# A change to a kernel

A Trainium2 kernel in raw Bass. Each change is traced through the code before it is run; then its result is given, and at the end why.

## The inputs

From the reference program:

~~~python
D_MODEL = 1024
BATCH = 1
SEQ = 512
DEPTH = 2
CTX_LEN = 256
GRID_W = 64
N_EVEN = (DEPTH + 1) // 2
N_ODD = DEPTH // 2
EPS = 1e-6
N_MOD = 6
D_FF = 4 * D_MODEL
C_HYENA = D_MODEL // 2
HYENA_ORDER = 2
HYENA_SHORT_W = 3
N_BANDS = 16
FILTER_EMB = 1 + 2 * N_BANDS
FILTER_HIDDEN = 64
DECAY_MIN = math.log(100.0) / 1.5
DECAY_MAX = math.log(100.0) / 0.3
DIFF_HEAD_DIM = 64
DIFF_V_DIM = 2 * DIFF_HEAD_DIM
DIFF_HEADS = (D_MODEL // 2) // DIFF_V_DIM
C_DIFF = DIFF_HEADS * DIFF_V_DIM
QK_WIDTH = DIFF_HEADS * 2 * DIFF_HEAD_DIM
HY_WIDTH = 3 * C_HYENA
D_EVEN_IN = HY_WIDTH + 2 * QK_WIDTH + C_DIFF
EVEN_SPLITS = (HY_WIDTH, HY_WIDTH + QK_WIDTH, HY_WIDTH + 2 * QK_WIDTH)
KV_START = HY_WIDTH + QK_WIDTH
ROPE_AXIS = DIFF_HEAD_DIM // 2
ROPE_BASE = 10000.0
Q_BLOCK = 128
D_RNN = 1280
RG_BLOCKS = 16
RG_BS = D_RNN // RG_BLOCKS
RG_CONV_W = 4
RG_CONV_LEFT = 2
RG_C = 8.0
kernel_name = 'hybrid_hyena_diffattn_rglru_dit'
~~~

The reference program's inputs, by name, type and shape:

~~~text
x: float32 [1, 512, 1024]
c: float32 [1, 1024]
ctx: float32 [1, 256, 1024]
c_ctx: float32 [1024]
ada_w: float32 [2, 1024, 6144]
ada_b: float32 [2, 6144]
norm1_g: float32 [2, 1024]
norm2_g: float32 [2, 1024]
mlp_w1: float32 [2, 1024, 4096]
mlp_w2: float32 [2, 4096, 1024]
final_g: float32 [1024]
ev_w_in: float32 [1, 1024, 3072]
ev_w_out: float32 [1, 1024, 1024]
hy_short_w: float32 [1, 3, 1536]
hy_short_b: float32 [1, 1536]
hy_f_w1: float32 [1, 33, 64]
hy_f_b1: float32 [1, 64]
hy_f_w2: float32 [1, 64, 64]
hy_f_b2: float32 [1, 64]
hy_f_w3: float32 [1, 64, 2048]
hy_f_b3: float32 [1, 2048]
hy_f_freq: float32 [1, 64]
hy_f_decay: float32 [1, 2, 2, 512]
hy_bias: float32 [1, 2, 512]
df_lq1: float32 [1, 64]
df_lk1: float32 [1, 64]
df_lq2: float32 [1, 64]
df_lk2: float32 [1, 64]
df_subln_g: float32 [1, 128]
od_w_in: float32 [1, 1024, 2560]
od_w_out: float32 [1, 1280, 1024]
rg_conv_w: float32 [1, 4, 1280]
rg_conv_b: float32 [1, 1280]
rg_wa: float32 [1, 2, 16, 80, 80]
rg_ba: float32 [1, 2, 1280]
rg_wx: float32 [1, 2, 16, 80, 80]
rg_bx: float32 [1, 2, 1280]
rg_lam: float32 [1, 2, 1280]
~~~

## The kernel

This version passes the check below. Parts that the changes do not touch are left out, as marked.

~~~python
import math
from contextlib import ExitStack
import numpy as np
import concourse.bass as bass
from concourse import mybir
F32 = mybir.dt.float32
F32R = mybir.dt.float32r
ALU = mybir.AluOpType
ACT = mybir.ActivationFunctionType
AX = mybir.AxisListType
P = 128
D = 1024
KT = D // P
LAT, CTX = 512, 256
TOK = LAT + CTX
TT = TOK // P
LT, CT = LAT // P, CTX // P
EPS = 1e-6
CH = 512
CHT = CH // P
HEADS = 4
HD = 64
DFF = 4096
DR = 1280
RT = DR // P
RB = 80
NCHUNK = 4
WCOLS = 256
RING = 4
LAM_INIT = 0.8 - 0.6 * math.exp(-0.3 * 0)
ADA_BLOCKS = 6 * D // WCOLS
# ... lines 32 to 42 left out
U_MLP0 = U_EVOUT + 8
U_ODIN = U_MLP0 + 64
# ... lines 45 to 50 stand in the diff
for _name, _n, _by in (("xt", KT, "a"), ("khat", 24, "a"), ("hyv", 4, "d"), ("v", 4, "a"), ("hyx", 8, "d"), ("qk", 8, "a"),
                       ("inv0", 4, "d"), ("inv1", 4, "d"), ("wout", KT, "d"),
                       ("mlp0", 0, "")):
    TILES[_name] = len(_order)
# ... lines 55 to 57 left out
    TILES[_name] = len(_order)
# ... lines 59 to 70 left out
FREED = []
# ... lines 72 to 81 left out
COL = {}
# ... lines 83 to 87 left out
CHUNK_T = 5
RECTS = []
PAIRS = []
for _b in range(8):
    _cuts = sorted({RB * _b, RB * (_b + 1)} | {128 * k for k in range(6) if RB * _b < 128 * k < RB * (_b + 1)})
    _parts = list(zip(_cuts[:-1], _cuts[1:]))
    for _r in _parts:
        for _c in _parts:
            RECTS.append((_b, _r[0], _r[1], _c[0], _c[1]))
            _pair = (_c[0] // 128, _r[0] // 128)
            if _pair not in PAIRS:
# ... lines 99 to 104 stand in the diff
    for n in (LAT, CTX):
# ... lines 106 to 130 left out
def backbone(nc, A, out):
    C = {n: A[n] for n in A if n.startswith("k_")}
    with ExitStack() as ctx:
        def sb(name, shape, at=ctx, dt=F32):
            return at.enter_context(nc.sbuf_tensor(name, shape, dt))
        def sem(name):
            return ctx.enter_context(nc.semaphore(name))
        XT = sb("XT", [P, KT, TOK])
        ring = sb("ring", [P, RING, KT * WCOLS])
        ident = sb("ident", [P, P])
        ones = sb("ones", [P, P])
# ... lines 142 to 145 left out
        rs = sb("rs", [P, TOK])
        tmpA = sb("tmpA", [P, 2, TOK])
# ... lines 148 to 153 stand in the diff
        with ExitStack() as s:
# ... lines 155 to 166 left out
            decay = sb("decay", [P, 2048], s)
# ... lines 168 to 174 stand in the diff
            with ExitStack() as s2:
# ... lines 176 to 179 left out
        with ExitStack() as s:
            vt = sb("vt", [P, TT, CH], s)
            qk = sb("qk", [P, 8, TOK], s)
# ... lines 183 to 190 left out
            with ExitStack() as s2:
                osb = sb("osb", [P, HEADS, TOK], s2)
                E = sb("E", [P, 4, TOK], s2)
                Am = sb("Am", [P, 2, TOK], s2)
                aT = sb("aT", [P, TT, TOK], s2)
                mx = sb("mx", [P, 48], s2)
# ... lines 197 to 199 left out
        with ExitStack() as s:
            sb("keep_vt", [P, TT, CH], s)
            con_lat = sb("con_lat", [P, 2, LT, LAT], s)
            con_ctx = sb("con_ctx", [P, 2, CT, CTX], s)
            KR = 2
            kring = sb("kring", [P, KR, 2, CH], s)
            pt = sb("pt", [P, 4, CH], s)
            sb("keep_osb", [P, HEADS, TOK], s)
            Y = sb("Y", [P, 2, TT, CH], s)
            Z = sb("Z", [P, 4, TOK], s)
            x12 = sb("x12", [P, 8, TOK], s)
        with ExitStack() as s:
            mixr = sb("mixr", [P, 2, KT, TOK], s, F32R)
            sb("keep_osb2", [P, HEADS, TOK], s)
            ws_o = sb("ws_o", [P, 2, 2, KT * P], s, F32R)
        with ExitStack() as s:
# ... lines 216 to 218 left out
            araw = sb("araw", [P, KT * WCOLS], s)
            aacc1 = sb("aacc1", [P, 2, WCOLS], s)
        with ExitStack() as s:
            gel = sb("gel", [P, RT, LAT], s)
            xc = sb("xc", [P, RT, TOK], s)
# ... lines 224 to 227 left out
                WG = sb("WG", [P, 2, 2, NP_, P], s2)
                Rg = sb("Rg", [P, CHUNK_T, TOK], s2)
                Ig = sb("Ig", [P, CHUNK_T, TOK], s2)
                Tg = sb("Tg", [P, CHUNK_T, TOK], s2)
                a2 = tmpA
                hs = sb("hs", [P, CHUNK_T, LAT], s2)
                hctx = sb("hctx", [P, CTX], s2)
# ... lines 235 to 247 left out
        ring2 = ring
        def unit_ws(u):
            for first, w in ((U_MLP1, ws_m), (U_ODOUT, ws_g), (U_ODIN, ws_d), (U_MLP0, ws_m), (U_EVOUT, ws_o),
                             (U_EVIN, ws_e)):
# ... lines 252 to 257 stand in the diff
        wl_ready = sem("wl_ready")
        ada_used = [sem("ada_used_dve"), sem("ada_used_pe")]
        ada_in = sem("ada_in")
        ada_sum = sem("ada_sum")
        arow_full = sem("arow_full")
        arow_ready = sem("arow_ready")
        arow_turned = sem("arow_turned")
# ... lines 265 to 270 left out
        ld_x12 = sem("ld_x12")
# ... lines 272 to 276 left out
        acc_full = sem("acc_full")
        acc_free = {"a": sem("acc_free_act"), "d": sem("acc_free_dve")}
# ... lines 279 to 289 left out
        ada_full = sem("ada_full")
# ... lines 291 to 316 left out
        s_full = sem("s_full")
        nmx_ready = sem("nmx_ready")
        exp_done = sem("exp_done")
        a_ready = sem("a_ready")
        at_full = sem("at_full")
        at_ready = sem("at_ready")
        o_full = sem("o_full")
        o_copied = sem("o_copied")
        osq_ready = sem("osq_ready")
        oss_full = sem("oss_full")
        oms_ready = sem("oms_ready")
        orms_ready = sem("orms_ready")
        on_ready = sem("on_ready")
        o_ready = sem("o_ready")
# ... lines 331 to 334 left out
        h_ready = sem("h_ready")
# ... lines 336 to 341 stand in the diff
        sig_ready = sem("sig_ready")
        tg_ready = sem("tg_ready")
        a_gate = sem("a_gate")
        bsq_ready = sem("bsq_ready")
        b_root = sem("b_root")
        hh_ready = sem("hh_ready")
        yo_ready = sem("yo_ready")
# ... lines 349 to 353 left out
        dve_chain = sem("dve_chain")
        ot_sent = [sem(f"ot_sent{i}") for i in range(2)]
        def col(name, m=0):
            i, at, _ = COL[name]
            return cols[:, i, at + m:at + m + 1]
        def colrange(name, a, n):
            i, at, _ = COL[name]
            return cols[:, i, at + a:at + a + n]
        def lat_ctx(both):
            return ((0, 0, LAT), (1, LAT, TOK)) if both else ((0, 0, LAT),)
        block = ctx.enter_context(nc.Block())
        @block.sync
        def _(sp):
# ... lines 367 to 408 left out
            sp.wait_ge(acc_full, TILES["hyv"])
            for i in range(KS):
                sp.wait_ge(kst_out[i], 16 * len(range(i, 24, KS)))
# ... lines 412 to 414 left out
            for j in range(12):
                load_block(B_EVIN + j, view(A["ev_w_in"][0], EVIN_COLS[j] * WCOLS))
                if j >= 6 and j % 2 == 0:
# ... lines 418 to 428 stand in the diff
                if n >= KR:
                    sp.wait_ge(y_ready, n - KR + 1)
                sp.dma_start(kring[:, n % KR, :, :], khat[n // TT, n % TT]).then_inc(k_in[n % KR], 16)
            for j in range(4):
                load_block(B_EVOUT + j, view(A["ev_w_out"][0], j * WCOLS))
# ... lines 434 to 472 stand in the diff
            for t in range(LT):
# ... lines 474 to 478 left out
        def _(pe):
            def claim(n, i=None, per=0):
                if n >= 2:
                    by, k = FREED[n - 2]
                    pe.wait_ge(acc_free[by], k if i is None else i * per + k)
# ... lines 484 to 528 left out
            def ada_pair(x):
                b = 2 * x + 1
                arrived(b)
                if x >= 1:
                    pe.wait_ge(arow_ready, x)
                for k in range(KT):
                    last = pe.matmul(M[0:2, 2, 0:WCOLS], silu_c[:, k, :], ring[:, b % RING, k * WCOLS:(k + 1) * WCOLS],
                                     start=(k == 0), stop=(k == KT - 1))
                last.then_inc(ada_used[1], 1)
            def ada_finish(x):
                pe.wait_ge(arow_ready, x + 1)
                for m in range(2):
                    at = 4 * (2 * x + 1) + 2 * m
                    last = pe.transpose(M[:, 3, at:at + 2], arow[0:2, m * P:(m + 1) * P], ident[0:2, 0:2])
                last.then_inc(arow_turned, 1)
                pe.wait_ge(ada_sum, x + 1)
                ada_columns(2 * x, aacc0).then_inc(ada_full, 1)
# ... lines 546 to 548 left out
            kn = TILES["khat"]
# ... lines 550 to 556 stand in the diff
                        c0 = (2 * o + f) * CH
# ... lines 558 to 564 stand in the diff
                        for part, src in ((0, hsum), (1, hdif)):
                            claim(kn)
                            for t in range(nt):
# ... lines 568 to 573 stand in the diff
                pe.wait_ge(sq_added, KT * norms[0])
                for _, a, z in lat_ctx(both):
                    last = pe.matmul(Mf[:, a:z], ones[:, :], rs[:, a:z], start=True, stop=True)
# ... lines 577 to 623 left out
            def flip(u):
                h, t = units[u]
                pe.wait_ge(a_ready, u + 1)
                if u >= 1:
                    pe.wait_ge(at_ready, u)
                for k in range(0 if t < LT else LT, TT):
                    last = pe.transpose(Mf[:, 1024 + k * P:1024 + (k + 1) * P], Am[:, u % 2, k * P:(k + 1) * P], ident[:, :])
                last.then_inc(at_full, 1)
            def values(h):
# ... lines 633 to 639 stand in the diff
                for k in range(LT, TT):
# ... lines 641 to 646 stand in the diff
                if u >= 1:
# ... lines 648 to 660 stand in the diff
                pe.wait_ge(vt_ready, TT * (2 * o + 1))
# ... lines 662 to 685 left out
            for j in range(KT):
# ... lines 687 to 689 left out
                project(n, U_EVOUT + j, mixr, ready=(mix_lo, lambda k: k + 1) if j == 0 else None
                        ).then_inc(acc_full, 1)
            def mlp(u0, n0, layer, both):
                h0 = 32 * layer
                ada = 0
                with pe.Fori(0, NCHUNK) as i:
                    for j in range(16):
                        split(u0 + j, i, 16)
# ... lines 698 to 704 stand in the diff
            def mlp_ready(n):
# ... lines 706 to 711 left out
            for j in range(2 * RT):
# ... lines 713 to 715 left out
                project(n, U_ODIN + j, xo, both=(j >= RT), ready=(hl_ready, lambda k: 2 * KT + k + 1) if j == 0 else None
                        ).then_inc(acc_full, 1)
# ... lines 718 to 724 stand in the diff
                        for g in range(2):
                            claim(n)
                            for x, p in enumerate(mine):
                                for _, a, z in lat_ctx(True):
# ... lines 729 to 731 left out
                            last.then_inc(acc_full, 1)
# ... lines 733 to 751 left out
        def _(act):
            chain = [0]
            def link(ins):
                chain[0] += 1
                ins.then_inc(act_chain, 1)
                act.wait_ge(act_chain, chain[0])
            def full(n, i=None, per=0):
                act.wait_ge(acc_full, n + 1 if i is None else i * per + n + 1)
# ... lines 760 to 773 left out
            def hi_unit(u, i=None, per=0):
# ... lines 775 to 779 left out
                if u >= 2:
                    old = UNIT_TILE[u - 2] + 1
                    act.wait_ge(acc_full, old if i is None else i * 16 + old)
                act.activation(w[:, u % 2, 0, 0:kt * P].rearrange("p (k n) -> p k n", k=kt), raw, ACT.Copy
                               ).then_inc(wh_ready, 1)
            kn = 0
            for o in range(2):
                for t in range(TT):
                    u = o * TT + t
                    act.wait_ge(sp_ready, 1)
                    if u >= 1:
# ... lines 791 to 800 stand in the diff
                    if kn >= KS:
                        act.wait_ge(kst_out[kn % KS], 16 * (kn // KS))
                    act.activation(kst[:, kn % KS, :], acc[:, n % 2, 0:CH], ACT.Copy,
# ... lines 804 to 809 stand in the diff
                shift = 24 * which
                for k in range(KT):
# ... lines 812 to 815 left out
                    act.activation(tmpA[:, k % 2, 0:w], XT[:, k, 0:w], ACT.Square).then_inc(sq_ready, 1)
                act.wait_ge(ms_ready, i + 1)
                act.activation(rs[:, 0:w], rs[:, 0:w], ACT.Sqrt).then_inc(rms_ready, 1)
# ... lines 819 to 867 left out
            def exps(u):
                for j in range(2):
# ... lines 870 to 872 left out
                    if g >= 4:
                        act.wait_ge(a_ready, (g - 4) // 2 + 1)
                    act.activation(E[:, g % 4, a:TOK], acc[:, j, a:TOK], ACT.Exp, bias=nmx[:, g:g + 1],
                                   scale=HD ** -0.5, accum_out=sm[:, g:g + 1]).then_inc(exp_done, 1)
            def take_turned(u):
# ... lines 878 to 880 left out
                if t == 0 and h >= 1:
# ... lines 882 to 887 stand in the diff
                if u >= 1:
                    take_turned(u - 1)
                    if (u - 1) % TT == TT - 1:
# ... lines 891 to 910 stand in the diff
                hi_unit(U_EVOUT + j)
            def mlp(n0, r0, both):
                w = TOK if both else LAT
                u0 = U_MLP0 if both else U_MLP1
                with act.Fori(0, NCHUNK) as i:
                    hi_unit(u0, i)
                    hi_unit(u0 + 1, i)
                    for j in range(8):
                        full(n0 + j, i, 16)
                        if j >= 2:
                            act.wait_ge(h2_ready, i * 8 + r0 + j - 1)
# ... lines 922 to 936 left out
            for j in range(2 * RT):
                n = TILES["g"] + j
                full(n)
                if j < RT:
                    act.activation(gel[:, j, :], acc[:, n % 2, 0:LAT], ACT.Gelu_apprx_tanh
                                   ).then_inc(acc_free["a"], 1)
                else:
                    act.activation(xc[:, j - RT, :], acc[:, n % 2, 0:TOK], ACT.Identity,
                                   scale=col("conv_w", RT + j), bias=col("conv_b", j - RT)).then_inc(u_mid, 1)
# ... lines 946 to 980 stand in the diff
                hi_unit(U_ODOUT + j)
            act.wait_ge(acc_free["d"], FREED[TILES["odout"] + KT - 1][1])
            normalise(3, xm, 1, 1, both=False)
            mlp(TILES["mlp1"], 32, False)
            act.wait_ge(acc_free["d"], FREED[TILES["out"] - 1][1])
# ... lines 986 to 995 left out
        def _(dve):
            chain = [0]
            def link(ins):
                chain[0] += 1
                ins.then_inc(dve_chain, 1)
                dve.wait_ge(dve_chain, chain[0])
            def full(n, i=None, per=0):
                dve.wait_ge(acc_full, n + 1 if i is None else i * per + n + 1)
# ... lines 1004 to 1028 left out
            dve.scalar_tensor_tensor(spl[:, 0, :], lam, -1.0, lam, ALU.mult, ALU.max).then_inc(sp_in, 1)
# ... lines 1030 to 1035 left out
            for m in range(19, 0, -2):
                link(dve.tensor_tensor(spl[:, 3, :], spl[:, 3, :], spl[:, 2, :], ALU.mult))
                link(dve.tensor_scalar(spl[:, 3, :], spl[:, 3, :], 1.0 / m, None, ALU.add))
# ... lines 1039 to 1047 stand in the diff
                link(dve.tensor_reduce(lams[:, i:i + 1], lamt[:, 2 * i, :], AX.X, ALU.add))
            dve.sem_inc(lam_arg, 1)
# ... lines 1050 to 1052 left out
            dve.tensor_scalar(lams[:, 3:4], col("subln"), 1.0 - LAM_INIT, None, ALU.mult).then_inc(sp_ready, 1)
            def modulation(l):
                src = M[:, 3, 0:96].rearrange("p (m c) -> p m c", c=2)
# ... lines 1056 to 1063 left out
            def ada_products(w, dst, step, then):
                for k in range(KT):
                    for c in range(2):
                        src = w[:, k * WCOLS:(k + 1) * WCOLS]
                        if k == 0:
                            last = dve.tensor_scalar(dst[:, c, :], src, silu_c[:, k, c:c + 1], None, ALU.mult)
                        else:
                            last = dve.scalar_tensor_tensor(dst[:, c, :], src, silu_c[:, k, c:c + 1], dst[:, c, :],
                                                            ALU.mult, ALU.add)
                    if k < KT - 1:
                        step(last, k)
                last.then_inc(then, 1)
            dve.wait_ge(silu_ready, 1)
# ... lines 1077 to 1089 stand in the diff
                    dve.wait_ge(h_env, u + 1)
                    if t == 0 and o == 1:
                        dve.wait_ge(acc_full, TILES["khat"] + 12)
                    dve.tensor_tensor(he[:, 0, :, :], M[:, 0:2, :], env[:, 0, :, :], ALU.mult).then_inc(h_used, 1)
                    dve.wait_ge(h_used, u + 1)
                    if t in (0, LT):
                        link(dve.memset(he[0:1, 0, 1, :], 0.0))
                        link(dve.tensor_tensor(he[0:1, 0, 0, :], he[0:1, 0, 0, :], hyb[0:1, o * CH:(o + 1) * CH],
                                               ALU.add))
# ... lines 1099 to 1104 stand in the diff
                for k in range(KT):
                    dve.wait_ge(sq_ready, i * KT + k + 1)
                    if k == 0:
                        dve.tensor_copy(rs[:, 0:w], tmpA[:, 0, 0:w]).then_inc(sq_added, 1)
                    else:
                        dve.wait_ge(sq_added, i * KT + k)
                        dve.tensor_tensor(rs[:, 0:w], rs[:, 0:w], tmpA[:, k % 2, 0:w], ALU.add).then_inc(sq_added, 1)
                dve.wait_ge(ss_full, i + 1)
                dve.tensor_scalar(rs[:, 0:w], Mf[:, 0:w], 1.0 / D, EPS, ALU.mult, ALU.add).then_inc(ms_ready, 1)
# ... lines 1114 to 1133 left out
            def taps(n, dst, mid, name, tiles, j, left, width):
# ... lines 1135 to 1137 left out
                for x, (tap, a, z) in enumerate(todo):
                    d = tap - left
                    lo, hi = (a - d, z) if d < 0 else (a, z - d)
                    ins = dve.scalar_tensor_tensor(dst[:, lo:hi], acc[:, n % 2, lo + d:hi + d],
# ... lines 1142 to 1144 left out
                    else:
                        ins.then_inc(acc_free["d"], 1)
# ... lines 1147 to 1150 left out
            for j in range(8):
                dve.wait_ge(swap_full, j + 1)
                if j >= 1:
                    dve.wait_ge(rope_done, j)
# ... lines 1155 to 1160 stand in the diff
                for j in range(2):
# ... lines 1162 to 1169 left out
                link(dve.tensor_scalar(E[:, g + 1, a:TOK], E[:, g + 1, a:TOK], rec[:, 2 * u + 1:2 * u + 2],
                                       lams[:, 2:3], ALU.mult, ALU.mult))
                if u >= 2:
# ... lines 1173 to 1187 stand in the diff
                    dve.wait_ge(fwd_full, g + 1)
                    dve.wait_ge(k_in[g % KR], 16 * (g // KR + 1))
                    if f == 0 and o == 1:
                        dve.wait_ge(acc_full, TILES["inv0"] + 4)
# ... lines 1192 to 1214 left out
            def mlp(n0, layer, both):
# ... lines 1216 to 1218 left out
                with dve.Fori(0, NCHUNK) as i:
                    dve.wait_ge(acc_free["d"], i * 8 + k)
                    ada = 0
                    for j in range(16):
# ... lines 1223 to 1237 left out
                        if layer == 0 and j in ADA_AFTER:
# ... lines 1239 to 1249 left out
                            dve.sem_inc(ada_used[0], 1)
# ... lines 1251 to 1257 left out
            dve.wait_ge(ada1_summed, ADA_BLOCKS)
            modulation(1)
            dve.wait_ge(mod_ready, 2)
# ... lines 1261 to 1297 stand in the diff
            mlp(TILES["mlp1"], 1, False)
            normalise(4, 1, 0, both=False, final=True)
        @block.gpsimd
        def _(pool):
            def lo_unit(u, i=None):
                _, raw = unit_raw(u)
# ... lines 1304 to 1309 left out
            def lo_stream(i, dst, both=True):
                w = TOK if both else LAT
                for k in range(KT):
                    pool.wait_ge(hi_ready, i * KT + k + 1)
# ... lines 1314 to 1324 stand in the diff
            for j in range(2, 24):
                lo_unit(U_EVIN + j)
            for k in range(KT):
                pool.wait_ge(mix_hi, k + 1)
                src = Z[:, k, :] if k < 4 else osb[:, k - 4, :]
                pool.tensor_tensor(mixr[:, 1, k, :], src, mixr[:, 0, k, :].bitcast(F32), ALU.subtract
                                   ).then_inc(mix_lo, 1)
# ... lines 1332 to 1340 stand in the diff
            for j in range(2, 2 * RT):
                lo_unit(U_ODIN + j)
            for k in range(RT):
# ... lines 1344 to 1366 left out
~~~

## The check

Each version is built for the chip and then run in the instruction-level simulator with its race detector on. The run must end, and the outputs must be finite and agree with the reference within bounds. A version can fail by a data race, a semaphore race, a deadlock, NaN or inf, wrong values, a read of memory that it has not written, or a refusal by the build. The simulator fills memory that was never written with NaN and refuses most reads of bytes that still belong to an earlier tile.

## Change 1, to the kernel above

~~~diff
--- before.py
+++ after.py
@@ -45,6 +45,7 @@
 U_ODOUT = U_ODIN + 20
 U_MLP1 = U_ODOUT + 8
 ADA_PER_CHUNK = ADA_BLOCKS // NCHUNK
+ADA_LOAD = (1, 4, 6, 8, 12, 14)
 ADA_AFTER = (1, 3, 5, 9, 11, 13)
 TILES = {}
 _order = []
@@ -99,6 +100,8 @@
                 PAIRS.append(_pair)
 PAIRS.sort()
 NP_ = len(PAIRS)
+GATE_TILES = [(ch, d, m) for ch in range(2) for d in range(2) for m in range(CHUNK_T)]
+GROUPS = [GATE_TILES[a:a + n] for q in range(4) for a, n in ((5 * q, 3), (5 * q + 3, 2))]
 def constants():
     out = {}
     feats = []
@@ -148,6 +151,7 @@
         tmpB = sb("tmpB", [P, 2, TOK])
         lams = sb("lams", [P, 4])
         spl = sb("spl", [P, 8, 20])
+        gbias = sb("gbias", [P, 2, 20])
         acc = ctx.enter_context(nc.psum_tensor("acc", [P, 2, 1024], F32))
         M = ctx.enter_context(nc.psum_tensor("M", [P, 4, 512], F32))
         Mf = M[:, :, :].rearrange("p a b -> p (a b)")
@@ -168,7 +172,8 @@
             hyb = sb("hyb", [1, 1024], s)
             env = sb("env", [P, 1, 2, CH], s)
             he = sb("he", [P, 1, 2, CH], s)
-            KS = 6
+            KS = 4
+            env0 = sb("env0", [P, NP_ * P], s)
             kst = sb("kst", [P, KS, CH], s)
             aacc0 = sb("aacc0", [P, 2, WCOLS], s)
             arow = sb("arow", [2, WCOLS], s)
@@ -252,6 +257,7 @@
                 if u >= first:
                     return w
         khat = nc.dram_tensor("khat", (2, TT, P, 2, CH), F32, kind="Internal").ap()
+        wgd = nc.dram_tensor("wgd", (2, P, 2, 2, NP_, P), F32, kind="Internal").ap()
         x12d = nc.dram_tensor("x12d", (8, P, TOK), F32, kind="Internal").ap()
         w_in = [sem(f"w_in{i}") for i in range(RING)]
         wh_ready = sem("wh_ready")
@@ -336,6 +342,7 @@
         g_ready = sem("g_ready")
         ld_wg = sem("ld_wg")
         wg_zero = sem("wg_zero")
+        wg_built = sem("wg_built")
         sp_exp = sem("sp_exp")
         sp_ready = sem("sp_ready")
         sp_in = sem("sp_in")
@@ -418,11 +425,11 @@
                     for x in range(4 * (j // 2 - 3), 4 * (j // 2 - 3) + 4) if j <= 8 else ():
                         sp.wait_ge(acc_free["d"], FREED[TILES["hyx"] + x][1])
                         sp.dma_start(x12d[x], stg[:, x % 4, :]).then_inc(x_out[x % 4], 16)
-            sp.wait_ge(o_ready, HEADS)
-            sp.wait_ge(o_full, HEADS)
             for i in range(4):
                 sp.wait_ge(x_out[i], 32)
+            sp.wait_ge(acc_full, TILES["qk"] + 8)
             sp.dma_start(x12[:, :, :], x12d.rearrange("c p n -> p c n")).then_inc(ld_x12, 16)
+            sp.wait_ge(o_full, HEADS)
             sp.dma_start(con_lat[:, :, :, :], C["k_con_lat"].rearrange("s k p n -> p s k n")).then_inc(ld_con, 16)
             sp.dma_start(con_ctx[:, :, :, :], C["k_con_ctx"].rearrange("s k p n -> p s k n")).then_inc(ld_con, 16)
             for n in range(2 * TT):
@@ -434,39 +441,23 @@
             def mlp_stream(b0, layer):
                 if layer:
                     sp.wait_ge(wl_ready, U_MLP1)
-                adas = A["ada_w"][1].rearrange("(k p) (c n) -> c p k n", p=P, n=WCOLS)
                 w1, w2 = A["mlp_w1"][layer], A["mlp_w2"][layer]
                 w1c = w1.rearrange("(k p) (c n) -> c p k n", p=P, n=WCOLS)
                 w2c = w2.rearrange("(c k p) n -> c p k n", p=P, k=KT)
                 with sp.Fori(0, NCHUNK) as i:
                     for j in range(4):
                         load_block(b0 + j, w1c[bass.ds(i * 4 + j, 1)].rearrange("c p k n -> p (c k) n"), i, 16)
-                        if layer == 0 and j < 3:
-                            ada_block(adas, i, j)
                     for j in range(4):
                         src = w2c[bass.ds(i, 1)].rearrange("c p k n -> p (c k) n")[:, :, j * WCOLS:(j + 1) * WCOLS]
                         load_block(b0 + 4 + j, src, i, 16)
-                        if layer == 0 and j < 3:
-                            ada_block(adas, i, 3 + j)
-            def ada_block(adas, i, x):
-                sp.wait_ge(ada_used[0], i * ADA_PER_CHUNK + ADA_BLOCKS // 2 + x)
-                sp.dma_start(araw[:, :].rearrange("p (k n) -> p k n", k=KT),
-                             adas[bass.ds(i * ADA_PER_CHUNK + x, 1)].rearrange("c p k n -> p (c k) n")
-                             ).then_inc(ada_in, 16)
             sp.wait_ge(acc_full, TILES["wout"] + KT)
             mlp_stream(B_MLP0, 0)
             for j in range(10):
                 load_block(B_ODIN + j, view(A["od_w_in"][0], j * WCOLS))
             for ch in range(2):
-                sp.wait_ge(wg_zero, 1)
-                if ch:
-                    sp.wait_ge(acc_full, TILES["gates"] + 20)
-                for g, w in enumerate((A["rg_wa"], A["rg_wx"])):
-                    for b, r0, r1, c0, c1 in RECTS:
-                        p = PAIRS.index((c0 // P, r0 // P))
-                        src = w[0, :, 8 * ch + b, r0 - RB * b:r1 - RB * b, c0 - RB * b:c1 - RB * b]
-                        dst = WG[r0 % P:r0 % P + r1 - r0, :, g, p, c0 % P:c0 % P + c1 - c0]
-                        sp.dma_start(dst, src.rearrange("d r c -> r d c")).then_inc(ld_wg, 16)
+                sp.wait_ge(wg_built, 16 * (2 + 4 * len(RECTS)))
+                sp.wait_ge(acc_full, TILES["gates"] + 20 * ch)
+                sp.dma_start(WG[:, :, :, :, :], wgd[ch]).then_inc(ld_wg, 16)
             for j in range(8):
                 load_block(B_ODOUT + j, view(A["od_w_out"][0], j * P, P, 0, RT))
             mlp_stream(B_MLP1, 1)
@@ -550,7 +541,6 @@
             for o in range(2):
                 for t in range(TT):
                     u = o * TT + t
-                    ada_pair(u)
                     if u >= 1:
                         pe.wait_ge(h_used, u)
                     for f in range(2):
@@ -558,7 +548,6 @@
                         last = pe.matmul(M[:, f, :], h2aug[:, t * P:(t + 1) * P], w3b[:, c0:c0 + CH],
                                          start=True, stop=True)
                     last.then_inc(h_mm, 1)
-                    ada_finish(u)
                 pe.wait_ge(h_sumdif, (o + 1) * TT)
                 for tab, nt, t0 in ((fil_lat, LT, 0), (fil_ctx, CT, LT)):
                     for m in range(nt):
@@ -568,6 +557,10 @@
                                 last = pe.matmul(acc[:, kn % 2, 0:CH], tab[:, part, t, m * P:(m + 1) * P],
                                                  src[:, t0 + t, :], start=(t == 0), stop=(t == nt - 1))
                             last.then_inc(acc_full, 1)
+                            if part == 0:
+                                ada_pair((kn - TILES["khat"]) // 2)
+                            else:
+                                ada_finish((kn - TILES["khat"]) // 2)
                             kn += 1
             def sum_squares(both=True):
                 norms[0] += 1
@@ -633,7 +626,7 @@
                 pe.wait_ge(at_ready, TT * (h + 1))
                 pe.wait_ge(vt_ready, 2 * TT)
                 if h >= 1:
-                    pe.wait_ge(o_copied, h)
+                    pe.wait_ge(oms_ready, h)
                 for k in range(TT):
                     v = V[:, k, h * P:(h + 1) * P]
                     last = pe.matmul(M[:, 0, :], v, aT[:, k, 0:LAT], start=(k == 0), stop=(k == TT - 1))
@@ -641,6 +634,11 @@
                     last = pe.matmul(M[:, 1, 0:CTX], V[:, k, h * P:(h + 1) * P], aT[:, k, LAT:TOK],
                                      start=(k == LT), stop=(k == TT - 1))
                 last.then_inc(o_full, 1)
+            def head_squares(h):
+                pe.wait_ge(osq_ready, h + 1)
+                for _, a, z in lat_ctx(True):
+                    last = pe.matmul(Mf[:, a:z], ones[:, :], tmpA[:, h % 2, a:z], start=True, stop=True)
+                last.then_inc(oss_full, 1)
             for u in range(len(units) + 1):
                 if u < len(units):
                     scores(u)
@@ -648,13 +646,9 @@
                     flip(u - 1)
                     if units[u - 1][1] == TT - 1:
                         values(units[u - 1][0])
-            for h in range(HEADS):
-                pe.wait_ge(osq_ready, h + 1)
-                if h >= 2:
-                    pe.wait_ge(oms_ready, h - 1)
-                for _, a, z in lat_ctx(True):
-                    last = pe.matmul(acc[:, h % 2, a:z], ones[:, :], E[:, h, a:z], start=True, stop=True)
-                last.then_inc(oss_full, 1)
+                if u >= TT + 1 and u % TT == 1:
+                    head_squares(u // TT - 1)
+            head_squares(HEADS - 1)
             pe.wait_ge(ld_con, 32)
             pe.wait_ge(oms_ready, HEADS)
             for o in range(2):
@@ -698,7 +692,7 @@
                         claim(n0 + j, i, 8)
                         ready = (h2_ready, lambda k: i * 8 + h0 + k + 1) if j == 8 else None
                         project(n0 + j, u0 + j, xm if j < 8 else hT, both=both, ready=ready).then_inc(acc_full, 1)
-                        if layer == 0 and j in ADA_AFTER:
+                        if layer == 0 and j - 2 in ADA_AFTER:
                             pe.wait_ge(ada_sum, i * ADA_PER_CHUNK + ADA_BLOCKS // 2 + ada + 1)
                             ada_columns(ada, aacc1, i).then_inc(ada1_summed, 1)
                             ada += 1
@@ -718,7 +712,7 @@
             pe.wait_ge(acc_free["d"], FREED[TILES["g"] + 2 * RT - 1][1])
             n = TILES["gates"]
             for ch in range(2):
-                pe.wait_ge(ld_wg, 16 * 2 * len(RECTS) * (ch + 1))
+                pe.wait_ge(ld_wg, 16 * (ch + 1))
                 for d in range(2):
                     for m in range(CHUNK_T):
                         mine = [p for p, (c, _) in enumerate(PAIRS) if c == m]
@@ -791,10 +785,6 @@
                         act.wait_ge(h_sumdif, u)
                     act.activation(env[:, 0, :, :].rearrange("p a b -> p (a b)"), decay[:, o * 2 * CH:(o + 1) * 2 * CH],
                                    ACT.Exp, scale=negt[:, t:t + 1]).then_inc(h_env, 1)
-                    act.wait_ge(ada_used[1], u + 1)
-                    if u >= 1:
-                        act.wait_ge(arow_turned, u)
-                    act.activation(arow[:, :], M[0:2, 2, 0:WCOLS], ACT.Copy).then_inc(arow_ready, 1)
                 for m in range(12):
                     n = TILES["khat"] + kn
                     full(n)
@@ -804,6 +794,12 @@
                                    scale=1.0 / (LAT if m < 8 else CTX)).then_inc(kst_ready, 1)
                     act.wait_ge(kst_ready, kn + 1)
                     act.sem_inc(acc_free["a"], 1)
+                    if m % 2 == 0:
+                        x = kn // 2
+                        act.wait_ge(ada_used[1], x + 1)
+                        if x >= 1:
+                            act.wait_ge(arow_turned, x)
+                        act.activation(arow[:, :], M[0:2, 2, 0:WCOLS], ACT.Copy).then_inc(arow_ready, 1)
                     kn += 1
             def normalise(i, dst, layer, which, both=True, final=False):
                 w = TOK if both else LAT
@@ -882,6 +878,9 @@
                     act.wait_ge(o_full, h)
                 src = Mf[:, 1024 + k0 * P:1024 + TOK].rearrange("p (k q) -> p k q", q=P)
                 act.activation(aT[:, k0:TT, t * P:(t + 1) * P], src, ACT.Copy).then_inc(at_ready, 1)
+            def head_root(h):
+                act.wait_ge(oms_ready, h + 1)
+                act.activation(rs[:, :], rs[:, :], ACT.Sqrt).then_inc(orms_ready, 1)
             for u in range(HEADS * TT + 1):
                 if u < HEADS * TT:
                     exps(u)
@@ -891,20 +890,17 @@
                         h = (u - 1) // TT
                         act.wait_ge(o_full, h + 1)
                         act.activation(osb[:, h, :], Mf[:, 0:TOK], ACT.Copy).then_inc(o_copied, 1)
-            for h in range(HEADS):
-                act.wait_ge(o_copied, h + 1)
-                act.wait_ge(a_ready, HEADS * TT)
-                act.activation(E[:, h, :], osb[:, h, :], ACT.Square).then_inc(osq_ready, 1)
-            for h in range(HEADS):
-                act.wait_ge(oms_ready, h + 1)
-                act.activation(rs[:, :], rs[:, :], ACT.Sqrt).then_inc(orms_ready, 1)
-                act.wait_ge(on_ready, h + 1)
-                act.activation(osb[:, h, :], osb[:, h, :], ACT.Copy, scale=lams[:, 3:4]).then_inc(o_ready, 1)
+                        act.wait_ge(o_copied, h + 1)
+                        act.activation(tmpA[:, h % 2, :], osb[:, h, :], ACT.Square).then_inc(osq_ready, 1)
+                if u > TT and u % TT == 2:
+                    head_root(u // TT - 1)
+            head_root(HEADS - 1)
             take_turned_channels(vt, 2 * TT)
             act.wait_ge(acc_full, TILES["inv1"] + 4)
             for k in range(HEADS):
                 act.wait_ge(acc_free["d"], FREED[TILES["inv1"] + k][1])
                 act.activation(mixr[:, 0, k, :], Z[:, k, :], ACT.Copy).then_inc(mix_hi, 1)
+            act.wait_ge(on_ready, HEADS)
             for k in range(HEADS):
                 act.activation(mixr[:, 0, 4 + k, :], osb[:, k, :], ACT.Copy).then_inc(mix_hi, 1)
             for j in range(KT):
@@ -946,35 +942,38 @@
                 if j + 2 < 2 * RT:
                     hi_unit(U_ODIN + j + 2)
             n = TILES["gates"]
-            q = 0
-            for ch in range(2):
-                for d in range(2):
-                    for m in range(CHUNK_T):
-                        t = CHUNK_T * ch + m
-                        if q >= 1:
-                            act.wait_ge(hh_ready, CHUNK_T * (q - 1) + m + 1)
-                        for dst, bias in ((Rg, "ba"), (Ig, "bx")):
-                            full(n)
-                            act.activation(dst[:, m, :], acc[:, n % 2, 0:TOK], ACT.Sigmoid,
-                                           bias=col(bias, d * RT + t)).then_inc(acc_free["a"], 1)
-                            n += 1
-                    act.wait_ge(acc_free["a"], FREED[n - 1][1])
-                    for m in range(CHUNK_T):
-                        v = d * RT + CHUNK_T * ch + m
-                        act.activation(Tg[:, m, :], Rg[:, m, :], ACT.Tanh, scale=spl[:, 6, v:v + 1]
-                                       ).then_inc(tg_ready, 1)
-                        x = CHUNK_T * q + m
-                        if x >= 2:
-                            act.wait_ge(bsq_ready, x - 1)
-                        act.activation(a2[:, x % 2, :], Rg[:, m, :], ACT.Exp, scale=spl[:, 7, v:v + 1]
-                                       ).then_inc(sig_ready, 1)
-                        act.activation(Rg[:, m, :], Rg[:, m, :], ACT.Exp, scale=spl[:, 5, v:v + 1]
-                                       ).then_inc(a_gate, 1)
-                    for m in range(CHUNK_T):
-                        act.wait_ge(bsq_ready, CHUNK_T * q + m + 1)
-                        act.activation(Tg[:, m, :], Tg[:, m, :], ACT.Sqrt).then_inc(b_root, 1)
-                    q += 1
+            for group in GROUPS:
+                for ch, d, m in group:
+                    x = GATE_TILES.index((ch, d, m))
+                    v = d * RT + CHUNK_T * ch + m
+                    if x >= CHUNK_T:
+                        act.wait_ge(hh_ready, x - CHUNK_T + 1)
+                    for dst, bias in ((Rg, 0), (Ig, 1)):
+                        full(n)
+                        act.activation(dst[:, x % CHUNK_T, :], acc[:, n % 2, 0:TOK], ACT.Tanh, scale=0.5,
+                                       bias=gbias[:, bias, v:v + 1]).then_inc(acc_free["a"], 1)
+                        n += 1
+                act.wait_ge(acc_free["a"], FREED[n - 1][1])
+                for ch, d, m in group:
+                    x = GATE_TILES.index((ch, d, m))
+                    v = d * RT + CHUNK_T * ch + m
+                    r = Rg[:, x % CHUNK_T, :]
+                    act.activation(Tg[:, x % CHUNK_T, :], r, ACT.Tanh, scale=spl[:, 6, v:v + 1],
+                                   bias=spl[:, 6, v:v + 1]).then_inc(tg_ready, 1)
+                    if x >= 2:
+                        act.wait_ge(bsq_ready, x - 1)
+                    act.activation(a2[:, x % 2, :], r, ACT.Exp, scale=spl[:, 7, v:v + 1], bias=spl[:, 7, v:v + 1]
+                                   ).then_inc(sig_ready, 1)
+                    act.activation(r, r, ACT.Exp, scale=spl[:, 5, v:v + 1], bias=spl[:, 5, v:v + 1]
+                                   ).then_inc(a_gate, 1)
+                for ch, d, m in group:
+                    x = GATE_TILES.index((ch, d, m))
+                    act.wait_ge(bsq_ready, x + 1)
+                    act.activation(Tg[:, x % CHUNK_T, :], Tg[:, x % CHUNK_T, :], ACT.Sqrt, scale=0.25
+                                   ).then_inc(b_root, 1)
             for k in range(RT):
+                if k == 0:
+                    act.wait_ge(hh_ready, 4 * CHUNK_T)
                 act.wait_ge(yo_ready, RT)
                 act.activation(gelr[:, 0, k, :], gel[:, k, :], ACT.Copy).then_inc(mix_hi, 1)
             for j in range(KT):
@@ -1039,9 +1038,11 @@
             link(dve.scalar_tensor_tensor(spl[:, 3, :], spl[:, 3, :], 2.0, spl[:, 1, :], ALU.mult, ALU.mult))
             link(dve.tensor_scalar(spl[:, 4, :], lam, -1.0, 0.0, ALU.mult, ALU.max))
             link(dve.tensor_tensor(spl[:, 4, :], spl[:, 4, :], spl[:, 3, :], ALU.add))
-            link(dve.tensor_scalar(spl[:, 5, :], spl[:, 4, :], -8.0, None, ALU.mult))
-            link(dve.tensor_scalar(spl[:, 6, :], spl[:, 4, :], 8.0, None, ALU.mult))
-            link(dve.tensor_scalar(spl[:, 7, :], spl[:, 4, :], -16.0, None, ALU.mult))
+            link(dve.tensor_scalar(spl[:, 5, :], spl[:, 4, :], -4.0, None, ALU.mult))
+            link(dve.tensor_scalar(spl[:, 6, :], spl[:, 4, :], 4.0, None, ALU.mult))
+            link(dve.tensor_scalar(spl[:, 7, :], spl[:, 4, :], -8.0, None, ALU.mult))
+            link(dve.tensor_scalar(gbias[:, 0, :], colrange("ba", 0, 20), 0.5, None, ALU.mult))
+            link(dve.tensor_scalar(gbias[:, 1, :], colrange("bx", 0, 20), 0.5, None, ALU.mult))
             dve.wait_ge(ld_lam, 64)
             for i in range(2):
                 link(dve.tensor_tensor(lamt[:, 2 * i, :], lamt[:, 2 * i, :], lamt[:, 2 * i + 1, :], ALU.mult))
@@ -1077,13 +1078,6 @@
             for o in range(2):
                 for t in range(TT):
                     u = o * TT + t
-                    b = 2 * u
-                    dve.wait_ge(w_in[b % RING], 16 * (b // RING + 1))
-                    if u >= 1:
-                        dve.wait_ge(ada_full, u)
-                    ada_products(ring[:, b % RING, :], aacc0, lambda ins, k: link(ins), ada_sum)
-                    dve.wait_ge(ada_sum, u + 1)
-                    dve.sem_inc(ada_used[0], 1)
                     if u == 0:
                         dve.wait_ge(acc_full, KT)
                     dve.wait_ge(h_mm, u + 1)
@@ -1099,6 +1093,14 @@
                     link(dve.tensor_tensor(hsum[:, t, :], he[:, 0, 0, :], he[:, 0, 1, :], ALU.add))
                     dve.tensor_tensor(hdif[:, t, :], he[:, 0, 0, :], he[:, 0, 1, :], ALU.subtract
                                       ).then_inc(h_sumdif, 1)
+                for x in range(o * TT, (o + 1) * TT):
+                    b = 2 * x
+                    dve.wait_ge(w_in[b % RING], 16 * (b // RING + 1))
+                    if x >= 1:
+                        dve.wait_ge(ada_full, x)
+                    ada_products(ring[:, b % RING, :], aacc0, lambda ins, k: link(ins), ada_sum)
+                    dve.wait_ge(ada_sum, x + 1)
+                    dve.sem_inc(ada_used[0], 1)
             def normalise(i, layer, which, both=True, final=False):
                 w = TOK if both else LAT
                 shift = 24 * which
@@ -1155,6 +1157,16 @@
                 link(dve.tensor_tensor(tmpB[:, 0, 0:LAT], M[:, j % 2, :], sinT[:, :], ALU.mult))
                 link(dve.tensor_tensor(qk[:, j, 0:LAT], qk[:, j, 0:LAT], cosT[:, :], ALU.mult))
                 dve.tensor_tensor(qk[:, j, 0:LAT], qk[:, j, 0:LAT], tmpB[:, 0, 0:LAT], ALU.add).then_inc(rope_done, 1)
+            def head_mean(h):
+                dve.wait_ge(oss_full, h + 1)
+                if h >= 1:
+                    dve.wait_ge(on_ready, h)
+                dve.tensor_scalar(rs[:, :], Mf[:, 0:TOK], 1.0 / P, EPS, ALU.mult, ALU.add).then_inc(oms_ready, 1)
+            def head_norm(h):
+                dve.wait_ge(orms_ready, h + 1)
+                link(dve.reciprocal(rs[:, :], rs[:, :]))
+                link(dve.tensor_tensor(osb[:, h, :], osb[:, h, :], rs[:, :], ALU.mult))
+                dve.tensor_scalar(osb[:, h, :], osb[:, h, :], lams[:, 3:4], None, ALU.mult).then_inc(on_ready, 1)
             dve.wait_ge(rope_done, 8)
             for u in range(HEADS * TT):
                 a = 0 if u % TT < LT else LAT
@@ -1173,15 +1185,12 @@
                     dve.wait_ge(at_full, u - 1)
                 dve.scalar_tensor_tensor(Am[:, u % 2, a:TOK], E[:, g, a:TOK], rec[:, 2 * u:2 * u + 1],
                                          E[:, g + 1, a:TOK], ALU.mult, ALU.add).then_inc(a_ready, 1)
-            for h in range(HEADS):
-                dve.wait_ge(oss_full, h + 1)
-                if h >= 1:
-                    dve.wait_ge(on_ready, h)
-                dve.tensor_scalar(rs[:, :], acc[:, h % 2, 0:TOK], 1.0 / P, EPS, ALU.mult, ALU.add
-                                  ).then_inc(oms_ready, 1)
-                dve.wait_ge(orms_ready, h + 1)
-                link(dve.reciprocal(rs[:, :], rs[:, :]))
-                dve.tensor_tensor(osb[:, h, :], osb[:, h, :], rs[:, :], ALU.mult).then_inc(on_ready, 1)
+                if u > TT and u % TT == 1:
+                    head_mean(u // TT - 1)
+                if u > TT and u % TT == 3:
+                    head_norm(u // TT - 1)
+            head_mean(HEADS - 1)
+            head_norm(HEADS - 1)
             for o in range(2):
                 for f in range(TT):
                     g = o * TT + f
@@ -1261,37 +1270,37 @@
             normalise(2, 1, 0)
             for j in range(RT):
                 taps(TILES["x"] + j, xc[:, j, :], 12 + j + 1, "conv_w", RT, j, 2, 4)
-            dve.memset(WG[:, :, :, :, :], 0.0).then_inc(wg_zero, 1)
-            q = 0
-            for ch in range(2):
-                for d in range(2):
-                    for m in range(CHUNK_T):
-                        x = CHUNK_T * q + m
-                        dve.wait_ge(sig_ready, x + 1)
-                        dve.scalar_tensor_tensor(Tg[:, m, :], a2[:, x % 2, :], 1.0, Tg[:, m, :], ALU.add, ALU.mult
-                                                 ).then_inc(bsq_ready, 1)
-                        link(dve.tensor_tensor(Ig[:, m, :], Ig[:, m, :], xc[:, CHUNK_T * ch + m, :], ALU.mult))
-                    for m in range(CHUNK_T):
-                        x = CHUNK_T * q + m
-                        dve.wait_ge(b_root, x + 1)
-                        dve.wait_ge(a_gate, x + 1)
-                        link(dve.tensor_tensor(Ig[:, m, :], Ig[:, m, :], Tg[:, m, :], ALU.mult))
-                        if d == 0:
-                            link(dve.tensor_tensor_scan(hctx[:, :], Rg[:, m, LAT:TOK], Ig[:, m, LAT:TOK], 0.0,
-                                                        ALU.mult, ALU.add))
-                            link(dve.tensor_tensor_scan(hs[:, m, :], Rg[:, m, 0:LAT], Ig[:, m, 0:LAT],
-                                                        hctx[:, CTX - 1:CTX], ALU.mult, ALU.add))
-                            dve.sem_inc(hh_ready, 1)
-                        else:
-                            link(dve.tensor_tensor_scan(hctx[:, ::-1], Rg[:, m, LAT:TOK][:, ::-1],
-                                                        Ig[:, m, LAT:TOK][:, ::-1], 0.0, ALU.mult, ALU.add))
-                            link(dve.tensor_tensor_scan(Tg[:, m, 0:LAT][:, ::-1], Rg[:, m, 0:LAT][:, ::-1],
-                                                        Ig[:, m, 0:LAT][:, ::-1], hctx[:, 0:1], ALU.mult, ALU.add))
-                            link(dve.tensor_tensor(hs[:, m, :], hs[:, m, :], Tg[:, m, 0:LAT], ALU.add))
-                            dve.sem_inc(hh_ready, 1)
-                            t = CHUNK_T * ch + m
-                            dve.tensor_tensor(gel[:, t, :], gel[:, t, :], hs[:, m, :], ALU.mult).then_inc(yo_ready, 1)
-                    q += 1
+            for group in GROUPS:
+                for ch, d, m in group:
+                    x = GATE_TILES.index((ch, d, m))
+                    s = x % CHUNK_T
+                    dve.wait_ge(sig_ready, x + 1)
+                    dve.scalar_tensor_tensor(Tg[:, s, :], a2[:, x % 2, :], 1.0, Tg[:, s, :], ALU.add, ALU.mult
+                                             ).then_inc(bsq_ready, 1)
+                    link(dve.scalar_tensor_tensor(Ig[:, s, :], Ig[:, s, :], 1.0, xc[:, CHUNK_T * ch + m, :],
+                                                  ALU.add, ALU.mult))
+                for ch, d, m in group:
+                    x = GATE_TILES.index((ch, d, m))
+                    s = x % CHUNK_T
+                    t = CHUNK_T * ch + m
+                    dve.wait_ge(b_root, x + 1)
+                    dve.wait_ge(a_gate, x + 1)
+                    link(dve.tensor_tensor(Ig[:, s, :], Ig[:, s, :], Tg[:, s, :], ALU.mult))
+                    if d == 0:
+                        link(dve.tensor_tensor_scan(hctx[:, :], Rg[:, s, LAT:TOK], Ig[:, s, LAT:TOK], 0.0,
+                                                    ALU.mult, ALU.add))
+                        dve.tensor_tensor_scan(hs[:, m, :], Rg[:, s, 0:LAT], Ig[:, s, 0:LAT],
+                                               hctx[:, CTX - 1:CTX], ALU.mult, ALU.add).then_inc(hh_ready, 1)
+                        dve.wait_ge(hh_ready, x + 1)
+                    else:
+                        link(dve.tensor_tensor_scan(hctx[:, ::-1], Rg[:, s, LAT:TOK][:, ::-1],
+                                                    Ig[:, s, LAT:TOK][:, ::-1], 0.0, ALU.mult, ALU.add))
+                        link(dve.tensor_tensor_scan(Tg[:, s, 0:LAT][:, ::-1], Rg[:, s, 0:LAT][:, ::-1],
+                                                    Ig[:, s, 0:LAT][:, ::-1], hctx[:, 0:1], ALU.mult, ALU.add))
+                        dve.tensor_tensor(hs[:, m, :], hs[:, m, :], Tg[:, s, 0:LAT], ALU.add).then_inc(hh_ready, 1)
+                        dve.wait_ge(hh_ready, x + 1)
+                        dve.tensor_tensor(gel[:, t, :], gel[:, t, :], hs[:, m, :], ALU.mult).then_inc(yo_ready, 1)
+                        dve.wait_ge(yo_ready, CHUNK_T * ch + m + 1)
             for m in range(KT):
                 residual(TILES["odout"] + m, m, 1, 16, False)
             normalise(3, 1, 1, both=False)
@@ -1314,11 +1323,26 @@
                     pool.wait_ge(y_full, i * KT + k + 1)
                     pool.tensor_tensor(dst[:, 1, k, 0:w], tmpB[:, k % 2, 0:w], dst[:, 0, k, 0:w].bitcast(F32),
                                        ALU.subtract).then_inc(hl_ready, 1)
+            pool.memset(env0[:, :], 0.0).then_inc(wg_zero, 1)
+            pool.wait_ge(wg_zero, 1)
+            for ch in range(2):
+                pool.dma_start(wgd[ch].rearrange("p d g n c -> p (d g n c)").rearrange("p (a b) -> p a b", a=4),
+                               env0[:, :].rearrange("p (a b) -> p a b", a=1).broadcast_to([P, 4, NP_ * P])
+                               ).then_inc(wg_built, 16)
+            pool.wait_ge(wg_built, 32)
             for n in range(24):
                 o, r = divmod(n, 12)
                 f, part = divmod(r, 2)
                 pool.wait_ge(kst_ready, n + 1)
                 pool.dma_start(khat[o, f, :, part, :], kst[:, n % KS, :]).then_inc(kst_out[n % KS], 16)
+                for x in range(n * 4 * len(RECTS) // 24, (n + 1) * 4 * len(RECTS) // 24):
+                    ch, g, x = x // (2 * len(RECTS)), x // len(RECTS) % 2, x % len(RECTS)
+                    b, r0, r1, c0, c1 = RECTS[x]
+                    w = (A["rg_wa"], A["rg_wx"])[g]
+                    p = PAIRS.index((c0 // P, r0 // P))
+                    src = w[0, :, 8 * ch + b, r0 - RB * b:r1 - RB * b, c0 - RB * b:c1 - RB * b]
+                    dst = wgd[ch, r0 % P:r0 % P + r1 - r0, :, g, p, c0 % P:c0 % P + c1 - c0]
+                    pool.dma_start(dst, src.rearrange("d r c -> r d c")).then_inc(wg_built, 16)
             lo_unit(U_EVIN)
             lo_unit(U_EVIN + 1)
             lo_stream(0, xn)
@@ -1332,9 +1356,16 @@
             for j in range(KT):
                 lo_unit(U_EVOUT + j)
             lo_stream(1, xm)
+            adas = A["ada_w"][1].rearrange("(k p) (c n) -> c p k n", p=P, n=WCOLS)
             with pool.Fori(0, NCHUNK) as i:
                 for j in range(16):
                     lo_unit(U_MLP0 + j, i)
+                    if j in ADA_LOAD:
+                        x = ADA_LOAD.index(j)
+                        pool.wait_ge(ada_used[0], i * ADA_PER_CHUNK + ADA_BLOCKS // 2 + x)
+                        pool.dma_start(araw[:, :].rearrange("p (k n) -> p k n", k=KT),
+                                       adas[bass.ds(i * ADA_PER_CHUNK + x, 1)].rearrange("c p k n -> p (c k) n")
+                                       ).then_inc(ada_in, 16)
             lo_unit(U_ODIN)
             lo_unit(U_ODIN + 1)
             lo_stream(2, xo)
~~~

### Trace

1. Hunks in order.
   - ADA_LOAD, GATE_TILES and GROUPS are new tables, and `gbias` [P,2,20] is a new persistent buffer.
   - KS goes from 6 to 4, and `env0` [P, NP_*P] is added to the filter scope.
   - `wgd` (DRAM) and `wg_built` are new; WG is now filled by one DMA per `ch`.
   - SP moves the `x12` load ahead of the `o_full` wait and drops the `o_ready` wait. It also loses the layer-1 ada loads, which go to gpsimd.
   - PE, ACT and DVE move the layer-0 ada work (M banks 2 and 3, `arow`, `aacc0`) from the filter loop into the khat loop.
   - The head norm moves into the attention loop (`tmpA`, `rs`, Mf columns 0 to 767).
   - The gates use Tanh in groups of 3 and 2, with DVE following the same groups.

2. Gate algebra. sigmoid(z) = (1+tanh(z/2))/2. `scale=0.5` with `gbias` = 0.5·b gives t. `spl[5..7]` are halved and used as both scale and bias, so exp(-4s(1+t)) equals exp(-8s·r); the tanh and the square follow in the same way. Ig becomes (t+1)·xc, which is 2·i·xc, and `scale=0.25` under Sqrt supplies the missing half. The values agree. `gbias` is written before `sp_ready`, which ACT awaits at its first env step. The line that loads the "ba" and "bx" columns is left out.

3. Gate slots. Groups are x=0-2, 3-4, 5-7, up to 18-19, in PE's (ch,d,m) order. At x=5 ACT waits `hh_ready` 1, given after tile 0's scan, so slot 0 is free. At x=19 it waits 15. `a2` at x=2 waits `bsq_ready` 1, which DVE gives without any later ACT work. `hctx` is rewritten only after the `hh_ready` x+1 wait. `hs` of ch=1 follows `yo_ready`, which totals 10 = RT.

4. `wgd`. Blocks 1, 3, 4 and 6 are cut by a 128 boundary, so len(RECTS) = 4+4·4 = 20 and NP_ = 13. Two zero fills bring `wg_built` to 32, awaited before any rectangle. The 80 rectangles bring it to 1312 = 16·(2+80), the value SP awaits. The fill shape is 4×1664 per partition, matching 2·2·13·128. `x` is unpacked from the old x, since the right side is evaluated first. WG is loaded after `acc_full` TILES["gates"], when every earlier projection has completed, and again after 20 gate tiles. PE waits 16 and then 32.

5. KS=4. SP's `len(range(i, 24, KS))` is 6, and ACT waits `16 * (kn // KS)` on `kn % KS`, matching gpsimd's `n % KS`. These counts close.

6. Ada in the khat loop. PE x=(kn-base)//2 runs 0 to 11, with the pair on even kn and the finish on odd. ACT copies `arow` on even m, after `ada_used[1]` x+1 and `arow_turned` x. DVE for o=0 does x=0..5 after its t loop, each waiting `ada_full` x. At x=0 PE's finish needs `ada_sum` 1, which needs only a weight block. At x=5 all three advance; DVE's o=1 then waits `acc_full` khat+12, already given. No cycle shows. Bank 2 is read by ACT before the next pair, through `arow_ready` x. SP's order of table loads against ada blocks is left out.

7. Head norm. PE calls `head_squares` at u=7, 13, 19 and at the end; DVE calls `head_mean` at the same u and `head_norm` two units later; ACT calls `head_root` at u=8, 14, 20 and at the end. values(1) at u=12 waits `oms_ready` 1, given by DVE at u=7. Squares write Mf 0:768 only after `osq_ready`, behind ACT's copy to `osb`. `rs` is reused after `on_ready` h. This part runs through.

8. The moved `x12` load: does its memory still serve attention? SP now waits only `x_out` and `acc_full` TILES["qk"]+8 before `sp.dma_start(x12[:, :, :], ...)`. That count means the qk projections are finished; attention has not yet run. The buffers come from nested scopes, so addresses are reused.
   - Third scope, bytes per partition from its base: keep_vt 12288, con_lat 16384 (28672), con_ctx 4096 (32768), kring 8192 (40960), pt 8192 (49152), keep_osb 12288 (61440), Y 24576 (86016), Z 12288 (98304). So x12 occupies 98304 to 122880.
   - The name `keep_osb` demands that `osb` stand at 49152, because osb is still read when mixr is built. `mixr` is 2·8·768·4 = 49152 bytes, and `keep_osb2` lands on the same offset, which confirms it.
   - Attention scope from osb at 49152: osb ends at 61440, E 12288 ends at 73728, Am 6144 at 79872, aT 18432 at 98304. Next comes `mx = sb("mx", [P, 48], s2)`, at 98304 to 98496.

   The first 192 bytes of x12's row are therefore mx, and whatever small buffers the three omitted lines allocate would follow inside x12 as well.

9. Does anything order that DMA against `mx`? By name and size, mx holds the score maxima of 48 (unit, map) pairs during attention; its writing lines are left out, but it lives for the u loop. The old order, `o_ready` HEADS and `o_full` HEADS before the load, placed the DMA behind all of attention. The new waits do not: score tiles come after qk+8, and SP has no later wait before the DMA. In the other direction, a hidden wait on `ld_x12` ahead of the scores could not have existed, because `ld_x12` used to rise only after every head was done, and the passing code would have deadlocked. So the DMA write and the attention statistics accesses are unordered. The Trainium skill's DMA page says the completion semaphore is the ordering a kernel author has, and none joins the two here. Loaded values could also be spoiled by later mx writes, giving wrong x12 lanes, but the conflict itself comes first.

10. Remaining places. con_lat and con_ctx still wait `o_full`, so qk is dead there. mixr's osb half waits `on_ready` HEADS. The layer-1 ada loads by gpsimd follow lo_stream(1), and araw is reloaded only after `ada_used[0]` 12+6i+x. PE's `j - 2 in ADA_AFTER` gives j=3,5,7,11,13,15, all inside 16.

11. Weighing. The only fault found is step 8: x12 starts exactly where aT ends, on mx, and its load has lost its ordering behind attention. It holds on every schedule, as no semaphore separates the two. The race detector should report it in the first layer's attention, before any output is compared. Wrong values would be the follow-on. The residual doubt is the hidden allocation and softmax lines.

Verdict before the run: it fails with a data race (chance of passing: 8 in 100).

### Result

The version failed with a data race.

~~~text
RaceCondition: Single-core race (core 0)
WRITE(mx) without proper synchronization with prior op WRITE(x12) that updates ld_x12 to 16, but this WRITE only waited on ld_x12 >= 0. The prior op is SDMA packets on HWDGE queue of SP (qSPDynamicHW) engines 0,1,2,3,4,5,6,7,8,9,10,11,12,13,14,15 (#84 on engine 0).
Prior Instruction I-187 :  SP DMACopy wait:S[acc_full]>=56 out=[dt.float32@x12_set:[[6144, 128], [768, 8], [1, 768]]] in=[dt.float32@x12d_set:[[768, 128], [98304, 8], [1, 768]]] queue=qSPDynamicHW mode=Copy oob_is_err=True cce_op=AluOpType.bypass single_packet=False ant_dge_precooked=True  update:S[ld_x12]+=16
Current Instruction I-8457 : DVE TensorReduce wait:S[s_full]>=1 out=[dt.float32@mx_set:[[48, 128], [1, 1]]] in=[dt.float32@acc_set:[[2048, 128], [1, 768]]] op=AluOpType.max axis=AxisListType.X  update:S[dve_chain]++1
~~~

## Trying a fix

Steps 8 and 9 found this: I-187 writes x12 after only acc_full>=56, that is TILES["qk"]+8, while I-8457 writes mx on the same bytes with ld_x12 >= 0. For an early load, x12 must start above mx and the other, likely small, statistics.

~~~diff
--- before.py
+++ after.py
@@ -213,4 +213,5 @@
             Y = sb("Y", [P, 2, TT, CH], s)
             Z = sb("Z", [P, 4, TOK], s)
+            sb("keep_stats", [P, 256], s)
             x12 = sb("x12", [P, 8, TOK], s)
         with ExitStack() as s:
~~~

x12 now starts at 99328, 1024 bytes above mx; four statistics buffers of 48 columns would need 768, so the early load should miss them all. The scope ends at 123904, below the printed gate buffers' total of 135168. The risks are a larger left-out buffer, a rope or staging buffer in the 1024 bytes newly covered, and a second fault later in attention or the gates. A pass is likelier than not. Chance of passing: 77 in 100.

The patched version passed the check.

The pass confirms that moving `x12` up by 1024 bytes cures the fault by separating the memory: the load stays early and no wait is added, at the price of 1024 bytes per partition. The forecast's four statistics buffers, and that nothing else in use lies in the range, rested on left-out lines; the pass bears out the placement, not that count. The patched version was not run on a chip. Restoring the wait for attention would also order the two, but give up the early load.

## Why change 1 failed

Memory that two scopes share, where one engine uses it in one and another engine's DMA writes it in the other, needs either separate bytes or a wait between that last use and that first write. The rule comes from the message and from the Trainium skill's DMA page: only the full completion count shows that the data has landed. In the first kernel `sp.wait_ge(o_ready, HEADS)` and `sp.wait_ge(o_full, HEADS)` kept the load off these bytes until attention was done with them. A chip can be harmed (not run): maxima overwritten, or `x12` spoiled.

The trace in hindsight. The forecast before the run was right. Steps 8 and 9 decided it, and they hold: the layout and the missing order. The message names that pair and settles the doubts about the hidden allocation and about an unseen wait.

Step 6 gives no reason for "already given", but it is true: just ahead of that wait DVE waits `h_mm` 7, and PE issues the o=1 filter matmuls only after the last o=0 khat tile.

The base of `osb` rested on left-out lines, inferred from `keep_osb`; the named pair bears it out. Steps 2 and 6 left a column load and SP's block order unseen; the patched version's pass shows no fault there.

To carry over. When a load into scope-reused memory is moved before the phase that last owned it, add up both scopes' offsets in bytes and check every tile of the old scope that is still in use, the small ones at its end included, against the loaded range, unless a wait still puts the load behind that phase.
